# A change to a kernel

A Trainium2 kernel in raw Bass. Each change is traced through the code before it is run; then its result is given, and at the end why.

## The inputs

From the reference program:

~~~python
D_MODEL = 1024
BATCH = 1
SEQ = 1024
DEPTH = 1
D_MIX = D_MODEL
HEAD_DIM = 64
N_Q_HEADS = 8
N_KV_HEADS = 2
Q_PER_KV = N_Q_HEADS // N_KV_HEADS
D_ATTN = N_Q_HEADS * HEAD_DIM
D_CONV = D_MIX - D_ATTN
CONV_WIDTH = 31
WINDOW = 128
BLOCK = 128
N_BUCKETS = 32
MAX_EXACT = N_BUCKETS // 2
MAX_DISTANCE = 128
D_FF = int(math.ceil(8 * D_MODEL / 3 / 256) * 256)
EPS = 1e-6
D_Q = N_Q_HEADS * HEAD_DIM
D_KV = N_KV_HEADS * HEAD_DIM
D_IN = D_Q + 2 * D_KV + 2 * D_CONV
CHUNK = 64
Q_BLOCK = 128
MEM_LEN = 256
MLA_HEADS = 4
MLA_Q_RANK = 256
MLA_KV_RANK = 128
MLA_NOPE = 64
MLA_ROPE = 32
MLA_V = 128
ROPE_THETA = 10000.0
FOX_HEADS = 4
FOX_DIM = 64
CHK_HEADS = 4
CHK_DIM = 64
CHK_LEFT = 8
BAND = (CHK_LEFT + 1) * CHUNK
REL_MAX = 128
REL_SIZE = (CHUNK - 1) + REL_MAX + 1
A_WIDTH = MLA_HEADS * MLA_V
B_WIDTH = FOX_HEADS * FOX_DIM
C_WIDTH = CHK_HEADS * CHK_DIM
MIX_WIDTH = A_WIDTH + B_WIDTH + C_WIDTH
IN_WIDTH = sum(IN_SIZES)
CROSS_HEADS = 4
CROSS_DIM = 128
def setup_inputs(seed=0):
    out = dict(first_inputs(seed))
    for name, value in second_inputs(seed + 1).items():
        if name != "x":
            out[name + "_2"] = value
    return out
def setup_inputs(seed=0):
    import zlib
    import numpy as np
    out = dict(_drawn_inputs(seed))
    spreads = {}
    factors = {'attn_sinks': 8.0,
     'q_norm_2': 6.653,
     'norm_cross_2': 8.0,
     'norm_mem_2': 8.0,
     'norm_ffn_2': 2.757}
    for name, (base, spread) in spreads.items():
        noise = np.random.default_rng([zlib.crc32(name.encode()), seed]).standard_normal(out[name].shape)
        drawn = base * np.exp(spread * noise) if base else spread * noise
        out[name] = jnp.asarray(drawn.astype(out[name].dtype))
    for name, factor in factors.items():
        out[name] = (out[name] * factor).astype(out[name].dtype)
    return out
~~~

## The kernel

This version passes the check below. Parts that the changes do not touch are left out, as marked.

~~~python
import math
from contextlib import ExitStack
import numpy as np
import concourse.bass as bass
from concourse import mybir
F32 = mybir.dt.float32
F32R = mybir.dt.float32r
ACT = mybir.ActivationFunctionType
ALU = mybir.AluOpType
AX = mybir.AxisListType
S = 1024
D = 1024
# ... lines 13 to 18 left out
TAPS = 31
KB = 1024
RT = D ** -0.5
RING = 5
# ... lines 23 to 25 left out
        self.port, self.sem, self.step, self.n, self.at = port, sem, step, 0, {}
    def up(self, key):
        self.n += self.step
        self.at[key] = self.n
        if self.port is not None:
            self.port.newest = (self, key)
        return self.sem, self.step
# ... lines 33 to 35 left out
class Port:
# ... lines 37 to 41 left out
    def wait_ge(self, signal, key):
        if self.counting:
            return
        value = signal.at[key]
        if self.met.get(signal.sem.name, 0) < value:
            self.met[signal.sem.name] = value
            self.e.wait_ge(signal.sem, value)
# ... lines 49 to 54 left out
def constants():
    ident = np.eye(128, dtype=np.float32)
# ... lines 57 to 80 left out
def weight_chunks(I, t2):
    plan, first = [], {}
    def cols(w, c0, nk=8, n=128):
        src = w[:, c0:c0 + n].rearrange("(k p) c -> p k c", p=128)
        plan.append((nk * n, [(lambda s: s[:, 0:nk * n].rearrange("p (k c) -> p k c", k=nk), src)]))
    def rows(w, ks, ranges):
# ... lines 87 to 113 left out
        first[name] = len(plan)
# ... lines 115 to 158 left out
        src = I["w_uq_2"][0][k * 128:(k + 1) * 128, :].rearrange("p (h c) -> p h c", h=4)
        for a, b, at in ((0, 96, 0), (80, 96, 96), (64, 80, 112)):
# ... lines 161 to 177 left out
UNITS = [(0, "A11"), (1, "A11"), (0, "A12"), (1, "A12")]
# ... lines 179 to 188 left out
def build(nc, ctx, I, out_dram):
    BASE = 16512
    off = {"stage": BASE, "wh": BASE + 8 * KB, "wl": BASE + (8 + 4 * RING) * KB}
# ... lines 192 to 197 left out
    def sb(name, shape, at, dt=F32):
        return nc.alloc_sbuf_tensor_at(name, shape, dt, offset=at)
    def big(name, shape, kb, dt=F32):
        return sb(name, shape, off["big"] + int(kb * KB), dt)
    P = ctx.enter_context(nc.psum_tensor("P", [128, 8, 512], F32))
# ... lines 203 to 211 left out
    at = off["small"]
# ... lines 213 to 217 left out
    ident, nhalf, epsc, sinks, nsink = (smalls[n] for n in ("ident", "nhalf", "epsc", "sinks", "nsink"))
    stats, causal, fbias = smalls["stats"], smalls["causal"], smalls["fbias"]
    ra = smalls["ra"][:, :].rearrange("p (a b) -> p a b", a=2)
    PE, AC, DV, PL = Port(), Port(), Port(), Port()
    SP = Port()
    engines = (PE, AC, DV, PL)
    def signal(port, name, step=1):
        return Signal(port, ctx.enter_context(nc.semaphore(name)), step)
    def landing(name):
        return signal(None, name, 16)
    mm, tp, sc, pv = (signal(PE, "pe_" + n) for n in ("products", "transposes", "scores", "values"))
    wh, ah, cp, ex, sq, gl = (signal(AC, "act_" + n) for n in (
        "weight_hi", "rows_hi", "copies", "exps", "squares", "gates"))
    al, ev, xn, res, mx, sm, tap, zf, wd = (signal(DV, "dve_" + n) for n in (
        "rows_lo", "evacuated", "normed", "residual", "maxima", "small", "taps", "fills", "weight_lo"))
# ... lines 233 to 238 stand in the diff
    l_const, l_misc, l_b1, l_b2, l_mem, l_kv, l_gout, l_nar, l_fb, l_rq, l_xkv = (landing("l_" + n) for n in (
        "const", "misc", "b1", "b2", "mem", "kv", "gout", "nar", "fb", "rq", "xkv"))
    l_gb, l_xr, l_h, l_ff = ([landing(f"l_{n}{i}") for i in range(2)] for n in ("gb", "xr", "h", "ff"))
    l_stage = [landing(f"l_stage{i}") for i in range(4)]
    l_raw = [landing(f"l_raw{i}") for i in range(12)]
    l_xd = [landing(f"l_xd{i}") for i in range(2)]
    l_t2 = [landing(f"l_t2{i}") for i in range(2)]
    l_x0 = [landing(f"l_x0{i}") for i in range(6)]
    l_sk = [landing(f"l_sk{i}") for i in range(3)]
# ... lines 248 to 254 stand in the diff
                port.wait_ge(*other.stage_end[stage_name])
    h1, h2, h3, h4 = (nc.dram_tensor(n, (S, D), F32, kind="Internal").ap() for n in ("h1", "h2", "h3", "h4"))
    ff_dram = nc.dram_tensor("ff_rows", (HF, 128, 7 * 512), F32, kind="Internal").ap()
# ... lines 258 to 262 left out
    def col(at, n=1):
# ... lines 264 to 266 left out
    plan, first = weight_chunks(I, t2_dram)
# ... lines 268 to 288 left out
    for n in range(len(plan)):
# ... lines 290 to 293 left out
        if name is None and down_name is None:
            halves = [((None, n), [2 * (n % RING), 2 * (n % RING) + 1])]
        elif name and i == 0:
            halves = [((name, u), [(2 * (n % RING) + u) % (2 * RING)]) for u in range(len(UNITS))]
        elif down_name and j == 0:
            halves = [(("down", down_name, u), [(2 * (sevens[down_name] % RING) + 5 + u) % (2 * RING)])
                      for u in range(len(DOWN))]
        else:
            halves = []
# ... lines 303 to 311 left out
    def ring_free(port, user):
        for before in ring_before[user]:
            if before is not None and before[0] == "down":
                port.wait_ge(*down_done(*before[1:]))
            elif before is not None:
                name, i = before
                port.wait_ge(*(chunk_done.get(i, (mm, None)) if name is None else (mm, (name, UNITS[i]))))
# ... lines 319 to 336 left out
        before = slot_before[n]
# ... lines 338 to 345 left out
    def load_to(c):
        e = SP.e
        while loaded[0] < min(c + 1, len(plan)):
# ... lines 349 to 352 left out
            if down_name and 28 <= i < 39:
                SP.wait_ge(l_t2[(i - 28) % 2], (down_name, i - 28))
            for dst, src in plan[n][1]:
                e.dma_start(dst(stage[place(n)]), src).then_inc(*l_stage[place(n)].up(n))
            loaded[0] += 1
    def send_to(c):
        e = AC.e
        while sent[0] < min(c + 1, len(plan)):
            n = sent[0]
            if in_sevens(n)[0] is None and in_downs(n)[0] is None:
                AC.wait_ge(l_stage[place(n)], n)
                ring_free(AC, (None, n))
                e.activation(WH[n % RING][:, 0:plan[n][0]], stage[place(n)][:, 0:plan[n][0]], ACT.Copy).then_inc(*wh.up(n))
            sent[0] += 1
    def low_half(port, n, sig):
        w = plan[n][0]
        port.wait_ge(wh, n)
        port.e.tensor_tensor(WL[n % RING][:, 0:w], stage[place(n)][:, 0:w], WH[n % RING][:, 0:w].bitcast(F32),
                             ALU.subtract).then_inc(*sig.up(n))
# ... lines 372 to 377 left out
    def low_by_dve_to(c):
        while lowered_by_dve[0] <= c:
            if lowered_by_dve[0] in lows_by_dve:
                low_half(DV, lowered_by_dve[0], wd)
            lowered_by_dve[0] += 1
    held = {}
    def exp_table():
        AC.wait_ge(zf, "nhalf")
        AC.e.activation(smalls["warm"][:, 0:1], nhalf[:, 0:1], ACT.Exp)
    def claim(b, sig, key):
        if b in held:
            PE.wait_ge(*held[b])
        held[b] = (sig, key)
# ... lines 391 to 395 left out
    def transposes(src, n, key, banks, ready):
        e = PE.e
        for g in range(0, n, 4):
            b, w = banks[g // 4], min(4, n - g)
            claim(b, al, (key, g))
            PE.wait_ge(l_const, "ident")
# ... lines 402 to 405 left out
    def transposed_hi(n, key, banks, t, k0, free=()):
# ... lines 407 to 414 left out
    def transposed_lo(n, key, banks, t, k0):
        e = DV.e
        for g in range(0, n, 4):
            b, w = banks[g // 4], min(4, n - g)
            DV.wait_ge(ah, (key, g))
            e.tensor_tensor(AL[:, k0 + g:k0 + g + w, 128 * t:128 * t + 128],
                            P[:, b, 0:128 * w].rearrange("p (k c) -> p k c", k=w),
                            AH[:, k0 + g:k0 + g + w, 128 * t:128 * t + 128].bitcast(F32),
                            ALU.subtract).then_inc(*al.up((key, g)))
# ... lines 424 to 426 left out
    def columns_group(key, i, th, c, b, freed, rows, nk=8, last=1):
        claim(b, *freed)
        PE.wait_ge(*lows(c))
        wait_rows(PE, rows)
# ... lines 431 to 437 left out
    def columns_part(key, i, th, c, b, freed, rows, ks):
        if ks[0] == 0:
            claim(b, *freed)
            PE.wait_ge(*lows(c))
            wait_rows(PE, rows)
# ... lines 443 to 451 left out
    def inverse_root(v, r, key, *ready):
        for w in ready:
            PL.wait_ge(*w)
        PL.wait_ge(zf, "nhalf")
        n = v.shape[1]
        PL.e.tensor_tensor(r, v, nhalf[:, 0:n], ALU.pow).then_inc(*rs.up(key))
    def inverse_rms(s, more, v, r, key, *ready):
        for w in ready:
            PL.wait_ge(*w)
        PL.wait_ge(zf, "eps")
# ... lines 462 to 470 left out
    class Pass:
# ... lines 472 to 527 left out
        def sums_pool(self, t):
            if self.g_post is not None:
                s0, v0, s1, v1, r1 = norm_cols(self.p, t)[0:5]
# ... lines 531 to 558 left out
        def squares_act(self, t, free=()):
# ... lines 560 to 566 left out
            e.activation(self.xn_of(t)[:, :], HT[t % 2][:, :], ACT.Square, scale=RT, accum_out=s2).then_inc(
# ... lines 568 to 584 left out
        def store(self, t):
            cs = slice(512 if t == 3 else 0, 1024)
            SP.wait_ge(xn, ("final", t))
            SP.e.dma_start(out_dram[128 * t:128 * t + 128, cs], XN[t % 4][:, cs]).then_inc(*l_out[t % 4].up(t))
# ... lines 589 to 599 left out
        kk, at = {"B11": (k, 0), "B21": (4 + k, 0), "B22": (4 + k, 512), "T1": (k, 512)}[op]
        return AH[:, kk, at:at + 512], AL[:, kk, at:at + 512]
    class PairedPass(Pass):
# ... lines 603 to 606 left out
        def part(self, op, u):
# ... lines 608 to 639 left out
        def turn_act(self, u, banks):
# ... lines 641 to 644 left out
            for i, op in enumerate(("B11", "B21")):
                AC.wait_ge(cp, (self.name, op, u))
                AC.e.activation(self.part(op, u)[0], self.whole(op, u), ACT.Copy).then_inc(
                    *ah.up(((self.name, u), 4 * i)))
        def turn_dve(self, u, banks):
            for i, op in enumerate(("B11", "B21")):
                hi, lo = self.part(op, u)
                DV.wait_ge(ah, ((self.name, u), 4 * i))
                DV.e.tensor_tensor(lo, self.whole(op, u), hi.bitcast(F32), ALU.subtract).then_inc(
                    *al.up(((self.name, u), 4 * i)))
        def late_act(self, u):
            AC.wait_ge(tp, ((self.name, u + 4), 4))
            AC.wait_ge(mm, (self.name, 1, u + 4))
            AC.e.activation(self.part("B22", u)[0], self.bank(self.late_banks(u)[1]), ACT.Copy).then_inc(
                *ah.up((self.name, "B22", u)))
        def late_dve(self, u):
# ... lines 661 to 665 left out
            e.tensor_tensor(t1, b12, self.whole("B11", u), ALU.subtract).then_inc(*ev.up((self.name, "T1", u)))
            DV.wait_ge(ah, (self.name, "B22", u))
            DV.wait_ge(ev, (self.name, "T1", u))
            e.tensor_tensor(t2, b22, t1, ALU.subtract).then_inc(*ev.up((self.name, "T2", u)))
            hi, lo = self.part("B22", u)
            e.tensor_tensor(lo, b22, hi.bitcast(F32), ALU.subtract).then_inc(*al.up((self.name, "B22", u)))
        def third_dve(self, u):
            t3 = self.whole("T3", u)
            DV.wait_ge(ev, (self.name, "T2", u))
            DV.e.tensor_tensor(t3, self.whole("T2", u), t3, ALU.subtract).then_inc(*ev.up((self.name, "T3", u)))
        def fourth_dve(self, u):
            t4 = self.whole("T4", u)
            DV.wait_ge(ev, (self.name, "T2", u))
            DV.e.tensor_tensor(t4, t4, self.whole("T2", u), ALU.subtract).then_inc(*ev.up((self.name, "T4", u)))
        def upper_act(self, op, u):
# ... lines 681 to 685 left out
            AC.e.activation(self.part(op, u)[0], self.whole(op, u), ACT.Copy).then_inc(*ah.up((self.name, op, u)))
        def lower_dve(self, op, u):
            hi, lo = self.part(op, u)
            DV.wait_ge(ah, (self.name, op, u))
            DV.e.tensor_tensor(lo, self.whole(op, u), hi.bitcast(F32), ALU.subtract).then_inc(
# ... lines 691 to 697 left out
    def rows_pe(ps, base, orders, slot, ready, last_turn=None):
        name, c = ps.name, base
        for j in range(2):
# ... lines 701 to 703 left out
            def products(t, p, c, ii):
# ... lines 705 to 715 left out
            for p in range(0, body):
                PE.wait_ge(*lows(c + p // 2))
                for t in range(NT):
# ... lines 719 to 721 left out
                    if last_turn and j == 0 and p == 1 and t == NT - 1:
                        claim_tile(t)
                        products(t, 0, c, 0).then_inc(*mm.up((name, j, "p", 0)))
# ... lines 725 to 774 left out
    x0 = [big(f"x0_{i}", [128, 1024], kb) for i, kb in enumerate((56, 60, 64, 68, 80, 84))]
    n0 = [big(f"n0_{i}", [128, 1024], 4 * i) for i in range(4)]
    q1 = big("q1", [128, 4, 1024], 0)
    kp1 = big("kp1", [128, 4, 1024], 16)
    v1 = big("v1", [128, 8, 128], 32)
    hp = big("hp", [128, 4, 1054], 36)
# ... lines 781 to 787 stand in the diff
    cwt = big("cwt", [128, 4, 34], 86.5)
# ... lines 789 to 796 stand in the diff
            if t >= 6:
                SP.wait_ge(xn, ("x", t - 6))
            e.dma_start(x0[t % 6][:, :], I["x"][128 * t:128 * t + 128, :]).then_inc(*l_x0[t % 6].up(t))
        e.dma_start(ident[:, :], I["c_ident"]).then_inc(*l_const.up("ident"))
# ... lines 801 to 809 left out
        e.dma_start(cw[0:31, :], I["conv_dw"]).then_inc(*l_cw.up("taps"))
        for i, name in enumerate(("conv_dw_b", "conv_ln_g", "conv_ln_b")):
            e.dma_start(cw[31 + i:32 + i, :], I[name].rearrange("(a n) -> a n", a=1)).then_inc(*l_cw.up(name))
# ... lines 813 to 825 left out
    def table_stores():
        e = AC.e
        for i, (a, n) in enumerate(TABLES):
            AC.wait_ge(ev, ("table", i))
            sk, m, w = (sk1, 8, 384) if i == 0 else (sk2, 4, 768)
            e.dma_start(bass.AP(sk, a, [[16 * w, m], [w, 16], [1, n]]),
                        tables[i][:, :].unsqueeze(1).to_broadcast([m, 16, n])).then_inc(*l_sk[i].up("all"))
# ... lines 833 to 837 left out
    def mixer1_loads():
# ... lines 839 to 842 left out
        for i in range(3):
            SP.wait_ge(l_sk[i], "all")
        skewed_load(b1, sk1, 8, 384, 256, l_b1)
        load_to(first["mem_k"] + 2)
    def x_square(t):
        s = norm_cols(1, t)[5]
        AC.wait_ge(l_x0[t % 6], t)
        if t >= 4:
            AC.wait_ge(tp, (("x", t - 4), 4))
        AC.e.activation(n0[t % 4][:, :], x0[t % 6][:, :], ACT.Square, scale=RT, accum_out=s).then_inc(*sq.up(("x", t)))
# ... lines 853 to 858 left out
        DV.e.scalar_tensor_tensor(n0[t % 4][:, :], x0[t % 6][:, :], norm_cols(1, t)[7], GB[1][:, :], ALU.mult,
                                  ALU.mult).then_inc(*xn.up(("x", t)))
# ... lines 861 to 871 stand in the diff
    def u_quarter(i, half):
        c, b, cs = first["u"] + i, u_bank(0, i, 0), slice(256 * half, 256 * half + 256)
        if half == 0:
            claim(b, *((gl, ("u", 0, 0)) if i == 0 else (ev, ("u", 0, 0))))
# ... lines 876 to 883 left out
    def turn_unit_matrix(n):
        PE.wait_ge(l_const, "ident")
        for _ in range(n):
            PE.e.transpose(P[:, 7, 0:128], ident[:, :], ident[:, :])
    def tables_pe():
        e = PE.e
        PE.wait_ge(l_misc, "all")
        PE.wait_ge(zf, "ones")
        claim(TABLE_BANKS[0], ev, ("table", 0))
        e.matmul(P[0:8, TABLE_BANKS[0], 0:383], rb1[0:33, :], oh1[:, :], start=True, stop=True).then_inc(*mm.up(("table", 0)))
        for i in (1, 2):
# ... lines 895 to 897 left out
            e.matmul(P[0:4, TABLE_BANKS[i], 0:n], rb2b[:, :], oh2b[:, a:a + n], start=False, stop=True).then_inc(
                *mm.up(("table", i)))
    def tables_dve():
        for i, (a, n) in enumerate(TABLES):
            m = 8 if i == 0 else 4
            DV.wait_ge(mm, ("table", i))
            DV.e.tensor_scalar(tables[i][:, :], P[0:m, TABLE_BANKS[i], 0:n], -1.0, None, ALU.mult).then_inc(*ev.up(("table", i)))
    def mixer1_pe():
# ... lines 906 to 917 left out
        PE.wait_ge(l_cw, "conv_ln_b")
        claim(6, ev, "cwt")
        for c in range(4):
            ins = e.transpose(P[:, 6, 34 * c:34 * c + 34], cw[0:34, 128 * c:128 * c + 128], ident[0:34, 0:34])
        ins.then_inc(*tp.up("cwt"))
        u_quarter(1, 1)
        x_turn_pe(5)
        u_unit(1, 0, 0)
# ... lines 926 to 932 stand in the diff
        PE.ends("u0")
        for c in range(2, 4):
# ... lines 935 to 938 left out
        for i, name in enumerate(KVQ):
            for th in range(2):
# ... lines 941 to 1044 stand in the diff
        hi(0)
        send_to(0)
        hi(1)
        x_square(2)
        x_square(3)
        send_to(1)
# ... lines 1051 to 1054 left out
        send_to(2)
# ... lines 1056 to 1058 left out
        send_to(3)
        gate(0, 0)
        hi(5)
# ... lines 1062 to 1071 stand in the diff
            for th in range(2):
                if c == 2 and th == 0:
# ... lines 1074 to 1079 stand in the diff
            b = KVQ_BANKS[name][th]
            AC.wait_ge(mm, (name, 0, th))
            after(AC, "u0")
            cs = slice(512 * th, 512 * th + 512)
            if name == "k":
                for g in range(2):
                    for s_ in range(2):
                        ins = e.activation(kp1[64 * s_:64 * s_ + 64, 2 * g + s_, cs], P[64 * g:64 * g + 64, b, :], ACT.Copy)
            elif name == "v":
                ins = e.activation(v1t[:, cs], P[:, b, :], ACT.Copy)
            else:
                ins = e.activation(q1[:, int(name[1]), cs], P[:, b, :], ACT.Copy, scale=-0.125)
            ins.then_inc(*cp.up((name, th)))
        for i, name in enumerate(KVQ):
            for th in range(2):
# ... lines 1095 to 1110 stand in the diff
        e.memset(rb1[32:33, :], 1.0).then_inc(*zf.up("ones"))
        def lo(t):
            transposed_lo(8, ("x", t), X_BANKS[t], t, 0)
        def glu(c, th):
            DV.wait_ge(gl, ("u", c, th))
            DV.wait_ge(mm, (("u", c), 1, th))
            if c in SPLIT:
                e.tensor_tensor(hp_split[:, c, :, 15 + 256 * th:271 + 256 * th],
                                P[:, u_bank(c, 1, th), :].rearrange("p (n two) -> p two n", two=2),
                                SG[th][:, :].rearrange("p (n two) -> p two n", two=2), ALU.mult).then_inc(*ev.up(("u", c, th)))
            else:
                e.tensor_tensor(hp[:, c, 30 + 512 * th:542 + 512 * th], P[:, u_bank(c, 1, th), :], SG[th][:, :],
                                ALU.mult).then_inc(*ev.up(("u", c, th)))
# ... lines 1124 to 1135 left out
        DV.wait_ge(tp, "cwt")
        DV.wait_ge(xn, ("x", 5))
        e.tensor_copy(cwt[:, :, :], P[:, 6, 0:136].rearrange("p (c w) -> p c w", c=4)).then_inc(*ev.up("cwt"))
        e.memset(hp[:, 0, 0:30], 0.0)
        e.memset(hp_split[:, 1:4, :, 0:15], 0.0).then_inc(*zf.up("hp"))
        DV.wait_ge(ev, "cwt")
        e.tensor_copy(tap_sums[:, :, 0:1], cwt[:, :, 0:1])
        pairs_of_taps = cwt[:, :, 1:31].rearrange("p c (j two) -> p c two j", two=2)
        e.tensor_tensor(tap_sums[:, :, 1:16], pairs_of_taps[:, :, 0, :], pairs_of_taps[:, :, 1, :], ALU.add).then_inc(
            *tap.up("tap_sums"))
        x_norm(6)
        lo(4)
        x_norm(7)
        low_by_dve_to(3)
# ... lines 1150 to 1183 stand in the diff
    def mixer1_pool():
        x_root(0)
        x_root(1)
        low_to(0)
        for t in range(2, 8):
# ... lines 1189 to 1200 stand in the diff
    mem_sq = sb("mem_sq", [128, 1024], off["ah"] + 16 * KB)
    memx = [sb(f"memx{i}", [128, 1024], off["ah"] + (24 + 4 * i) * KB) for i in range(2)]
    gmem = sb("gmem", [128, 1024], off["al"] + 24 * KB)
    xk_out = sb("xk_out", [128, 4, 256], off["al"] + 28 * KB)
    xv_out = sb("xv_out", [128, 2, 512], off["ah"] + 24 * KB)
    yc1 = [big(f"yc1_{i}", [128, 512], 36 + 2 * i) for i in range(NT)]
# ... lines 1207 to 1213 stand in the diff
    def swa_steps():
        for i in range(N1 + 4):
            if 8 <= i <= 11:
# ... lines 1217 to 1231 left out
        at = 128 + 24 * (n % 3)
        return [col(at + 8 * i, 8) for i in range(3)]
    def conv_cols(tb):
        at = 280 + 10 * (tb % 4)
# ... lines 1236 to 1238 left out
    def mem_loads():
        e = SP.e
        after(SP, "q3")
# ... lines 1242 to 1245 left out
        for t in range(2):
            SP.wait_ge(cp, ("xv", t))
        e.dma_start(kv_dram[0], xk_out[:, :, :].rearrange("p a b -> p (a b)")).then_inc(*l_kv.up("k"))
# ... lines 1249 to 1254 stand in the diff
            claim(b, mx, ("swa", i))
            PE.wait_ge(cp, ("q%d" % g, 0 if n < 4 else 1))
            for th in range(2):
                PE.wait_ge(cp, ("k", th))
            PE.wait_ge(pz, "kp1")
            for j in range(2):
                ins = e.matmul(P[:, b, 256 * j:256 * j + W], q1[:, g, 128 * n:128 * n + 128],
                               kp1[:, 2 * (g // 2) + j, 128 * (n + 1) - W:128 * (n + 1)], start=True, stop=True)
            ins.then_inc(*sc.up(("swa", i)))
        def turns(i):
# ... lines 1265 to 1267 left out
            PE.wait_ge(nr, ("swa", i))
# ... lines 1269 to 1273 left out
        def values(i):
# ... lines 1275 to 1279 left out
            for gg in range(2):
                PE.wait_ge(cp, ("v1", gg))
            for kb in range(nb):
                for j in range(2):
                    ins = e.matmul(P[64 * j:64 * j + 64, b, 128 * g:128 * g + 128],
                                   v1[:, n + 1 - nb + kb, 64 * (g // 2):64 * (g // 2) + 64],
                                   pt1[i % 2][:, nb * j + kb, :], start=kb == 0, stop=kb == nb - 1)
            ins.then_inc(*pv.up(("swa", i)))
        def conv_rows(c, tb):
            at = 64 * (tb - tb % 2)
            if c in SPLIT:
                return acc_split[:, c, tb % 2, at:at + 128]
            return acc[:, c, :].rearrange("p (n two) -> p two n", two=2)[:, tb % 2, at:at + 128]
        def conv_turn(tb):
# ... lines 1294 to 1300 stand in the diff
        def mem_turn(i, g):
            b = SWA_BANK["mem", i, g]
            claim(b, al, ("mem", i, g))
            PE.wait_ge(xn, ("mem", i))
            for j in range(4):
                kk = 4 * g + j
                ins = e.transpose(P[:, b, 128 * j:128 * j + 128], memx[i][:, 128 * kk:128 * kk + 128], ident[:, :])
# ... lines 1308 to 1353 left out
    def swa_act():
# ... lines 1355 to 1362 left out
        def exps(i):
# ... lines 1364 to 1367 left out
            AC.wait_ge(pz, ("sink", i))
            for j in range(2):
                ins = e.activation(s[:, j, 0:W + 1], s[:, j, 0:W + 1], ACT.Exp, bias=nm[:, 2 * g + j:2 * g + j + 1],
                                   scale=-1.0, accum_out=rsum[:, 2 * g + j:2 * g + j + 1])
            ins.then_inc(*ex.up(("swa", i)))
        for i in range(N1 + 4):
# ... lines 1374 to 1383 left out
            for tb in conv_step(i - 3):
# ... lines 1385 to 1387 left out
                e.activation(yc1[tb][:, :], yc1[tb][:, :], ACT.Identity, bias=conv_cols(tb)[4],
                             scale=conv_cols(tb)[3]).then_inc(*cp.up(("yn", tb)))
# ... lines 1390 to 1392 left out
            if i in (5, 6):
# ... lines 1394 to 1397 left out
                e.activation(mem_sq[:, :], memx[k][:, :], ACT.Square, scale=RT, accum_out=mem_cols(k)[0]).then_inc(
# ... lines 1399 to 1417 left out
    def swa_dve():
# ... lines 1419 to 1425 left out
        def inverse_sums(i):
# ... lines 1427 to 1429 left out
            if i >= 12:
                DV.wait_ge(nr, ("swa", i - 12))
            e.reciprocal(rden[:, 2 * g:2 * g + 2], rsum[:, 2 * g:2 * g + 2]).then_inc(*sm.up(("swa_rden", i)))
        def maxima(i):
# ... lines 1434 to 1441 left out
            elif i < 2:
                DV.wait_ge(tp, ("v1", 1))
            for j in range(2):
                ins = e.tensor_tensor_reduce(out=s[:, j, 1:W + 1], in0=P[:, b, 256 * j:256 * j + W],
                                             in1=b1[:, 2 * g + j, 256 - W:256], scale=1.0,
# ... lines 1447 to 1449 left out
        def conv_stat(tb):
            bs, mv = conv_cols(tb)[0:2]
            DV.wait_ge(cp, ("yc", tb))
# ... lines 1453 to 1458 stand in the diff
            if 1 <= i <= N1:
                inverse_sums(i - 1)
            if i in LOW_AT and i > 15:
                low_by_dve_to(LOW_AT[i])
            if 9 <= i <= 12:
                k, g = (i - 9) // 2, (i - 9) % 2
                DV.wait_ge(ah, ("mem", k, g))
                e.tensor_tensor(ML[:, 4 * g:4 * g + 4, 128 * k:128 * k + 128],
                                P[:, SWA_BANK["mem", k, g], :].rearrange("p (k c) -> p k c", k=4),
                                MH[:, 4 * g:4 * g + 4, 128 * k:128 * k + 128].bitcast(F32),
                                ALU.subtract).then_inc(*al.up(("mem", k, g)))
# ... lines 1470 to 1479 left out
                                    ALU.add).then_inc(*ev.up(("yn", tb)))
            if i in (7, 8):
                k = i - 7
# ... lines 1483 to 1489 stand in the diff
                z_dve(0, i - N1 - 1)
        z_dve(0, 3)
        o_dve(7)
        DV.ends("swa")
    def swa_pool():
        def sink_column(i):
            if i < 2:
                PL.wait_ge(tp, ("v1", 1))
# ... lines 1498 to 1501 left out
            PL.e.tensor_copy(s1[i % 4][:, :, 0:1], nsink[:, 2 * g:2 * g + 2].unsqueeze(2)).then_inc(*pz.up(("sink", i)))
        def normalised(i):
            (n, g), W = swa[i], swa_width(i)
            p = s1[i % 4][:, :, 1:W + 1]
# ... lines 1506 to 1512 stand in the diff
            if i < N1 - 2:
                sink_column(i + 2)
# ... lines 1515 to 1521 left out
            for tb in conv_step(i - 1):
# ... lines 1523 to 1527 left out
                PL.e.tensor_tensor(d, epsc[:, 1:2], v, ALU.subtract).then_inc(*ro.up(("yc", tb)))
# ... lines 1529 to 1543 left out
    def z_act(th, c):
# ... lines 1545 to 1550 left out
        AC.e.activation(ZS[c][:, :], P[:, LN_BANKS[th][c], :], ACT.Silu, bias=cwt[:, c, 33:34],
                        scale=cwt[:, c, 32:33]).then_inc(*gl.up(("z", th, c)))
# ... lines 1553 to 1557 left out
    def z_dve(th, c):
# ... lines 1559 to 1565 left out
        DV.e.tensor_tensor(ZL[:, c, cs], ZS[c][:, :], ZH[:, c, cs].bitcast(F32), ALU.subtract).then_inc(
# ... lines 1567 to 1575 left out
        for th in range(2):
# ... lines 1577 to 1598 left out
        for th in range(2):
# ... lines 1600 to 1611 left out
    def pw_dve():
        e = DV.e
        for th in range(2):
            for m in range(4):
                cs = slice(512 * th, 512 * th + 512)
                DV.wait_ge(ah, ("pw", th, m))
                e.tensor_tensor(token_order(AL[:, 4 + m, cs]), conv_order(P[:, PW_BANKS[th][m], :]),
                                token_order(AH[:, 4 + m, cs].bitcast(F32)), ALU.subtract).then_inc(*al.up(("pw", th, m)))
# ... lines 1620 to 1638 left out
    def down_began(name):
        def began(port):
            port.wait_ge(mm, (name, (NF - 1, "S4")))
            port.wait_ge(wl, (name, (NF - 1, "S4")))
            for p in (HF - 2, HF - 1):
                port.wait_ge(l_ff[p % 2], (name, p, 2))
                port.wait_ge(l_t2[p % 2], (name, p))
            port.wait_ge(wd, (name, "d", DOWN_AT["S2", HF - 1]))
        return began
    class DownPass(Pass):
# ... lines 1649 to 1671 left out
        def junk_free(self, port, t):
            before = self.previous(t)
            if before is not None:
                port.wait_ge(*((l_out[before % 4], before) if self.new is None else (tp, ((self.name, before), 4))))
# ... lines 1676 to 1679 left out
        def square(self, t, key, cs, s):
            self.junk_free(AC, t)
            AC.e.activation(self.xn_of(t)[:, cs], CR[t][:, cs], ACT.Square, scale=RT, accum_out=s).then_inc(
# ... lines 1683 to 1720 left out
        def first_square_pool(self, t):
            s, v = norm_cols(self.p, t)[0:2]
            PL.wait_ge(zf, "eps")
# ... lines 1724 to 1911 left out
    ES = {u: sb(f"es{i}", [128, 512], off["extra"] + 2 * KB * i) for i, u in enumerate(EARLY_SUMS)}
    ES[2, "S2"] = ES[0, "S2"]
    class Ffn:
# ... lines 1915 to 1924 left out
        def halves(self, m, op):
# ... lines 1926 to 2084 left out
        def silu(self, m, b):
            dst = self.block(m, b)
# ... lines 2087 to 2249 left out
        def sums(self, m, op):
# ... lines 2251 to 2253 left out
            def times(b, src):
# ... lines 2255 to 2260 left out
                dst = self.block(m, b)
# ... lines 2262 to 2561 left out
        at = 326 + 8 * (i % 4)
        return col(at, 4), col(at + 4, 4)
    def head_cols(x):
        at = 358 + 2 * (x % 4)
# ... lines 2566 to 2573 left out
    class Heads:
# ... lines 2575 to 2579 left out
        def pt(self, x, g, w):
# ... lines 2581 to 2702 left out
        def copy_turned(self, port, x):
            nb = self.view(x)[0] // 128
            for g in range(0, nb, 4):
# ... lines 2706 to 2712 left out
                dst = self.pt(x, g, w)
                src = P[:, turn_at[(self.kind, x, g)], 0:128 * w].rearrange("p (k c) -> p k c", c=128)
                if port is DV:
                    port.e.tensor_copy(dst, src).then_inc(*ev.up((self.kind, "pt", x, g)))
# ... lines 2717 to 2720 left out
        def act(self):
            e = AC.e
            self.began(AC)
            for it in range(self.steps()):
# ... lines 2725 to 2731 left out
                if it < self.n:
                    i, h = self.at(it)
                    W, _, src = self.view(it)
                    dst = self.probs[it % 3][:, 0:W]
# ... lines 2736 to 2741 left out
                    e.activation(dst, dst if self.biased else src, ACT.Exp, bias=head_cols(it)[0],
                                 scale=-1.0 if self.biased else 1.0, accum_out=head_rows(i)[0][:, h:h + 1]).then_inc(*ex.up((self.kind, it)))
# ... lines 2744 to 2834 left out
    fk2 = [sb(f"fk2_{i}", [128, 1024], off["extra"] + 4 * KB * i, F32R) for i in range(3)] + [big("fk2_3", [128, 1024], 4, F32R)]
# ... lines 2836 to 2842 left out
    def token_group(key, base, per, width, bank, freed, rows, between=None, tiles=range(NT)):
# ... lines 2844 to 2880 left out
        for th in (1, 0):
# ... lines 2882 to 2955 left out
        for th in (1, 0):
# ... lines 2957 to 2969 left out
    class Chunked(Heads):
# ... lines 2971 to 2975 left out
        pairs_out = [sb(f"po2_{i}", [128, 128], off["extra"] + 3 * KB + 512 * i) for i in range(2)]
        def pt(self, x, g, w):
# ... lines 2978 to 3002 left out
        def maximum(self, x):
            W, _, src = self.view(x)
            dst, bias = self.probs[x % 3][:, 0:W], b2[:, x % 4, 640 - W:640]
            if W > 512:
                dst, bias = (v_.rearrange("p (a n) -> p a n", a=2) for v_ in (dst, bias))
# ... lines 3008 to 3046 left out
        at = 378 + 6 * (t % 4)
# ... lines 3048 to 3109 left out
        for th in range(2):
# ... lines 3111 to 3260 left out
    class Fox(Heads):
# ... lines 3262 to 3274 left out
        def pt(self, x, g, w):
# ... lines 3276 to 3429 left out
        src = P[:, mla_bank(name, x, th), :]
        key, cs = ((name, x) if name == "mv" else (name, x, th)), slice(512 * th, 512 * th + 512)
# ... lines 3432 to 3473 left out
        probs = [sb(f"p4_{i}", [128, 1024], off["extra"] + 4 * KB * i) for i in range(3)]
# ... lines 3475 to 3558 left out
    def xq_pe():
        c = first["xq"]
        behind = {(0, 0): wo_pass.last_turns[:1], (1, 0): wo_pass.last_turns[1:]}
        for m, th in XQ_ORDER:
# ... lines 3563 to 3566 left out
    def xq_act():
        e = AC.e
        c = first["xq"]
        def queries(m, th):
            AC.wait_ge(mm, ("xq", m, th))
            after(AC, "wo")
            e.activation(xq[:, m, 512 * th:512 * th + 512], P[:, xq_bank(m, th), :], ACT.Copy,
                         scale=128 ** -0.5).then_inc(*cp.up(("xq", m, th)))
# ... lines 3575 to 3596 left out
    class Cross(Fox):
# ... lines 3598 to 3600 left out
        pt, maximum, turns_by_dve, before_last_turn = Heads.pt, Heads.maximum, Heads.turns_by_dve, Heads.before_last_turn
# ... lines 3602 to 3793 left out
~~~

## The check

Each version is built for the chip and then run in the instruction-level simulator with its race detector on. The run must end, and the outputs must be finite and agree with the reference within bounds. A version can fail by a data race, a semaphore race, a deadlock, NaN or inf, wrong values, a read of memory that it has not written, or a refusal by the build. The simulator fills memory that was never written with NaN and refuses most reads of bytes that still belong to an earlier tile. The race detector takes semaphore waits and drains, with what follows from them, as order. Queue order serves between TensorE's matmuls and transposes, except in the row-tile case below; on another engine it does not order a compute instruction's write after an earlier compute instruction's read, whatever the distance. It also counts as data races, when nothing orders them, two engines on one PSUM bank and 32-partition quadrant, reads included; two matmuls from different row tiles of one tiling mode into one bank and quadrant; and two Pool instructions in which different Q7 cores both read or both write the same 16 partitions, the cores being counted from each operand's start partition. A wait on an engine's compute instruction covers its earlier compute instructions. Most reads of SBUF or PSUM bytes last written under another tensor's name are refused, padding included.

## Change 1, to the kernel above

~~~diff
--- before.py
+++ after.py
@@ -233,6 +233,8 @@
     wl, rs, ro, pz = (signal(PL, "pool_" + n) for n in ("weight_lo", "inverse_roots", "rope", "fills"))
     ws = signal(PL, "pool_weight_sums")
     su = signal(DV, "dve_weight_sums")
+    ep = signal(AC, "act_tap_products")
+    pt = signal(PL, "pool_taps")
     nr = signal(PL, "pool_normalised")
     l_cw = landing("l_cw")
     l_last = landing("l_last")
@@ -248,7 +250,7 @@
     l_out = [landing(f"l_out{i}") for i in range(4)]
     signals = [mm, tp, sc, pv, wh, ah, cp, ex, sq, gl, al, ev, xn, res, mx, sm, tap, zf, wd, wl, rs, ro, pz, ws, l_const,
                l_misc, l_b1, l_b2, l_mem, l_kv, l_gout, l_nar, l_fb, l_rq, l_xkv, *l_stage, *l_gb, *l_xr, *l_h,
-               *l_x0, l_cw, l_last, *l_sk, *l_out, *l_ff, *l_raw, *l_t2, *l_xd, su, nr]
+               *l_x0, l_cw, l_last, *l_sk, *l_out, *l_ff, *l_raw, *l_t2, *l_xd, su, ep, pt, nr]
     def after(port, stage_name):
         for other in engines:
             if stage_name in other.stage_end:
@@ -781,7 +783,7 @@
     acc = big("acc", [128, 4, 1024], 52.5)
     b1 = big("b1", [128, 8, 256], 68.5)
     s1 = [big(f"s1_{i}", [128, 2, 257], 76.5 + 2.5 * i) for i in range(2)] + [
-        sb(f"s1_{i}", [128, 2, 257], off["extra"] + 10592 + 2080 * (i - 2)) for i in (2, 3)]
+        sb(f"s1_{i}", [128, 2, 257], off["extra"] + 256 + 8 * KB + 2080 * (i - 2)) for i in (2, 3)]
     v1t = big("v1t", [128, 1024], 76.5)
     pt1 = [big(f"pt1_{i}", [128, 4, 128], 82.5 + 2 * i) for i in range(2)]
     tables = [big(f"table{i}", [m, n], kb) for i, (m, n, kb) in enumerate(((8, 383, 72), (4, 512, 73.5), (4, 255, 35)))]
@@ -789,8 +791,8 @@
     hp_split = hp[:, :, :].rearrange("p c (two n) -> p c two n", two=2)
     acc_split = acc[:, :, :].rearrange("p c (two n) -> p c two n", two=2)
     SPLIT = (1, 2, 3)
-    odd_taps = {c: sb(f"odd_taps{c}", [128, 513], off["extra"] + 2080 * i) for i, c in enumerate(SPLIT)}
-    tap_sums = sb("tap_sums", [128, 4, 16], off["extra"] + 2080 * len(SPLIT))
+    tap_sums = sb("tap_sums", [128, 4, 16], off["extra"])
+    tap_products = [sb(f"tap_product{i}", [128, 512], off["extra"] + 256 + 2 * KB * i) for i in range(2)]
     def input_loads():
         e = SP.e
         def row(t):
@@ -861,11 +863,12 @@
     def x_turn_pe(t):
         transposes(n0[t % 4], 8, ("x", t), X_BANKS[t], (xn, ("x", t)))
     def u_bank(c, i, th):
-        return (((0, 1), (4, 5)), ((6, 7), (0, 1)), ((4, 5), (6, 7)), ((0, 1), (2, 3)))[c][th][i]
-    TABLE_BANKS = (2, 3, 6)
-    FIRST_HALVES = 23
+        return (((0, 1), (4, 5)), ((6, 7), (0, 1)), ((4, 5), (6, 7)), ((0, 1), (4, 5)))[c][th][i]
+    TABLE_BANKS = (6, 7, 0)
+    GATE_AFTER = {(1, 0): 0, (2, 0): 1, (3, 0): 2, (0, 1): 1, (2, 1): 0, (3, 1): 2}
     KVQ = ("k", "v", "q0", "q1", "q2", "q3")
-    KVQ_BANKS = {"k": (4, 5), "v": (6, 7), "q0": (0, 1), "q1": (4, 5), "q2": (6, 7), "q3": (2, 3)}
+    KVQ_BANKS = {"k": (6, 7), "v": (0, 1), "q0": (4, 5), "q1": (6, 7), "q2": (0, 1), "q3": (4, 5)}
+    TAP_BANKS = (2, 3)
     def u_unit(c, i, th):
         freed = (gl, ("u", c, th)) if i == 0 else (ev, ("u", c, th))
         columns_group(("u", c), i, th, first["u"] + 2 * c + i, u_bank(c, i, th), freed, rows_of("x", th))
@@ -926,7 +929,7 @@
         x_turn_pe(6)
         x_turn_pe(7)
         u_unit(1, 1, 0)
-        for c in range(2):
+        for c in (1, 0):
             for i in range(2):
                 u_unit(c, i, 1)
         tables_pe()
@@ -941,104 +944,117 @@
                 columns_group(name, 0, th, c + i, KVQ_BANKS[name][th], (cp, (name, th)), rows_of("x", th))
             if name == "q0":
                 for g in range(2):
-                    claim(2 + g, cp, ("v1", g))
+                    claim(g, cp, ("v1", g))
                     for th in range(2):
                         PE.wait_ge(cp, ("v", th))
                     for j in range(4):
                         t = 4 * g + j
-                        ins = e.transpose(P[:, 2 + g, 128 * j:128 * j + 128], v1t[:, 128 * t:128 * t + 128], ident[:, :])
+                        ins = e.transpose(P[:, g, 128 * j:128 * j + 128], v1t[:, 128 * t:128 * t + 128], ident[:, :])
                     ins.then_inc(*tp.up(("v1", g)))
         PE.ends("q3")
-    taps, last_tap, split_last = [], {}, {}
+    taps, last_tap, products, pool_taps = [], {}, [], []
     def in_turn(first, second):
         mixed, first, second = [], list(first), list(second)
         while first or second:
             mixed += first[0:1] + second[0:1]
             del first[0:1], second[0:1]
         return mixed
-    def split_ops(c):
-        return in_turn([("even", c, j) for j in range(16)], [("odd", c, j) for j in range(1, 16)]) + [
-            (name, c, 0) for name in ("both", "rows", "first")] + [("sum", c, j) for j in range(16)]
     def add_taps(c):
-        if c in SPLIT:
-            taps[:] = in_turn(taps, split_ops(c))
-        else:
-            taps[:] = in_turn(taps, [(c, w, 512, 1024) for w in range(FIRST_HALVES)] + [
-                (c, w, 0, 1024) for w in range(FIRST_HALVES, TAPS)])
-    def split_op(name, c, j):
+        taps.extend(in_turn([("even", c, j) for j in range(16)], [("odd", c, j) for j in range(1, 16)]) + [
+            (name, c, 0) for name in ("rows", "edge", "first", "both")] + [("sum", c, j) for j in range(16)] + [("out", c, 0)])
+    def split_tap(name, c, j):
         e = DV.e
         x_even, x_odd, y_even, y_odd = hp_split[:, c, 0, :], hp_split[:, c, 1, :], acc_split[:, c, 0, :], acc_split[:, c, 1, :]
-        t_odd, bias = odd_taps[c], cwt[:, c, 31:32]
+        even, odd = (P[:, b, :] for b in TAP_BANKS)
+        bias = cwt[:, c, 31:32]
         def behind(*names):
             for n in names:
-                if (n, c) in split_last:
-                    DV.wait_ge(tap, split_last[n, c])
-        if j == (1 if name == "odd" else 0) and name in ("even", "odd"):
+                if (n, c) in last_tap:
+                    DV.wait_ge(tap, last_tap[n, c])
+        if (name, j) in (("even", 0), ("odd", 1)):
             for th in range(2):
                 DV.wait_ge(ev, ("u", c, th))
             DV.wait_ge(ev, "cwt")
             DV.wait_ge(zf, "hp")
+            if c - 1 in SPLIT:
+                DV.wait_ge(tap, ("out", c - 1, 0))
         if name == "even":
             w = cwt[:, c, 2 * j:2 * j + 1]
             if j == 0:
-                ins = e.tensor_scalar(y_even, x_even[:, 0:512], w, None, ALU.mult)
+                ins = e.tensor_scalar(even, x_even[:, 0:512], w, None, ALU.mult)
             else:
                 behind("even")
-                ins = e.scalar_tensor_tensor(y_even, x_even[:, j:j + 512], w, y_even, ALU.mult, ALU.add)
+                ins = e.scalar_tensor_tensor(even, x_even[:, j:j + 512], w, even, ALU.mult, ALU.add)
         elif name == "odd":
-            w, src = cwt[:, c, 2 * j - 1:2 * j], x_odd[:, j - 1:j + 512]
+            w, src = cwt[:, c, 2 * j - 1:2 * j], x_odd[:, j:j + 512]
             if j == 1:
-                ins = e.tensor_scalar(t_odd[:, :], src, w, None, ALU.mult)
+                ins = e.tensor_scalar(odd, src, w, None, ALU.mult)
             else:
                 behind("odd")
-                ins = e.scalar_tensor_tensor(t_odd[:, :], src, w, t_odd[:, :], ALU.mult, ALU.add)
+                ins = e.scalar_tensor_tensor(y_odd if j == 15 else odd, src, w, odd, ALU.mult, ALU.add)
+        elif name == "rows":
+            behind("even", "odd")
+            ins = e.tensor_tensor(x_even, x_even, x_odd, ALU.add)
+        elif name == "edge":
+            ins = e.tensor_scalar(y_even[:, 0:1], even[:, 0:1], bias, None, ALU.add)
+        elif name == "first":
+            ins = e.scalar_tensor_tensor(y_even[:, 1:512], even[:, 1:512], bias, y_odd[:, 0:511], ALU.add, ALU.add)
         elif name == "both":
-            behind("even", "odd")
-            ins = e.scalar_tensor_tensor(y_odd, y_even, bias, t_odd[:, 1:513], ALU.subtract, ALU.add)
-        elif name == "rows":
-            behind("even")
-            ins = e.tensor_tensor(x_even, x_even, x_odd, ALU.add)
-        elif name == "first":
-            behind("both")
-            ins = e.scalar_tensor_tensor(y_even, y_even, bias, t_odd[:, 0:512], ALU.add, ALU.add)
+            ins = e.scalar_tensor_tensor(odd, even, bias, y_odd, ALU.subtract, ALU.add)
+        elif name == "sum":
+            part = (odd, even)[j % 2]
+            DV.wait_ge(tap, "tap_sums")
+            behind("both", "rows")
+            if j >= 2:
+                DV.wait_ge(tap, ("sum", c, j - 2))
+            w = tap_sums[:, c, j:j + 1]
+            if j == 1:
+                ins = e.tensor_scalar(part, x_even[:, 1:513], w, None, ALU.mult)
+            else:
+                ins = e.scalar_tensor_tensor(y_odd if j == 14 else part, x_even[:, j:j + 512], w, part, ALU.mult,
+                                             ALU.add if j else ALU.subtract)
         else:
-            behind("both", "rows", "sum")
-            DV.wait_ge(tap, "tap_sums")
-            ins = e.scalar_tensor_tensor(y_odd, x_even[:, j:j + 512], tap_sums[:, c, j:j + 1], y_odd, ALU.mult,
-                                         ALU.add if j else ALU.subtract)
+            behind("sum")
+            ins = e.tensor_tensor(y_odd, even, y_odd, ALU.add)
         ins.then_inc(*tap.up((name, c, j)))
-        split_last[name, c] = (name, c, j)
-    def one_tap(c, w, a, b):
-        e = DV.e
-        src, dst = hp[:, c, w + a:w + b], acc[:, c, a:b]
-        key = (c, w) if b - a == 1024 else (c, w, a)
-        if w == 0:
-            for th in range(a // 512, b // 512):
-                DV.wait_ge(ev, ("u", c, th))
-            DV.wait_ge(ev, "cwt")
-            DV.wait_ge(zf, "hp")
-            e.tensor_scalar(dst, src, cwt[:, c, 0:1], cwt[:, c, 31:32], ALU.mult, ALU.add).then_inc(*tap.up(key))
-        else:
-            DV.wait_ge(tap, last_tap[c])
-            e.scalar_tensor_tensor(dst, src, cwt[:, c, w:w + 1], dst, ALU.mult, ALU.add).then_inc(*tap.up(key))
-        last_tap[c] = key
-    def some_taps(halves):
-        while taps and halves > 0:
-            op = taps.pop(0)
-            if len(op) == 3:
-                split_op(*op)
-                halves -= 1.1
+        last_tap[name, c] = (name, c, j)
+    def some_taps(n):
+        while taps and n > 0:
+            split_tap(*taps.pop(0))
+            n -= 1
+    def tap_columns(th, w=0):
+        return slice(512 * th + w, 512 * th + w + 512)
+    def some_products(n):
+        while products and n > 0:
+            th, w = products.pop(0)
+            if w == 0:
+                AC.wait_ge(ev, ("u", 0, th))
+                AC.wait_ge(ev, "cwt")
+                AC.wait_ge(zf, "hp")
+                AC.e.activation(acc[:, 0, tap_columns(th)], hp[:, 0, tap_columns(th)], ACT.Identity, bias=cwt[:, 0, 31:32],
+                                scale=cwt[:, 0, 0:1]).then_inc(*ep.up((th, 0)))
             else:
-                one_tap(*op)
-                halves -= (op[3] - op[2]) // 512
+                k = 30 * th + w - 1
+                if k >= 2:
+                    AC.wait_ge(pt, (k - 2) // 30 * 100 + (k - 2) % 30 + 1)
+                AC.e.activation(tap_products[k % 2][:, :], hp[:, 0, tap_columns(th, w)], ACT.Copy,
+                                scale=cwt[:, 0, w:w + 1]).then_inc(*ep.up((th, w)))
+            n -= 1
+    def pool_tap(th, w):
+        PL.wait_ge(ep, (th, w))
+        if w > 1:
+            PL.wait_ge(pt, 100 * th + w - 1)
+        PL.e.tensor_tensor(acc[:, 0, tap_columns(th)], acc[:, 0, tap_columns(th)],
+                           tap_products[(30 * th + w - 1) % 2][:, :], ALU.add).then_inc(*pt.up(100 * th + w))
     def mixer1_act():
         e = AC.e
+        del products[:]
         def hi(t):
             transposed_hi(8, ("x", t), X_BANKS[t], t, 0)
         def gate(c, th):
             AC.wait_ge(mm, (("u", c), 0, th))
-            if c:
-                AC.wait_ge(ev, ("u", c - 1, th))
+            if (c, th) in GATE_AFTER:
+                AC.wait_ge(ev, ("u", GATE_AFTER[c, th], th))
             e.activation(SG[th][:, :], P[:, u_bank(c, 0, th), :], ACT.Sigmoid).then_inc(*gl.up(("u", c, th)))
         x_square(0)
         x_square(1)
@@ -1062,10 +1078,14 @@
         send_to(4)
         hi(6)
         hi(7)
+        products.extend((th, w) for th in range(2) for w in range(TAPS))
+        some_products(4)
         gate(1, 0)
+        some_products(7)
+        gate(1, 1)
+        send_to(5)
+        some_products(8)
         gate(0, 1)
-        send_to(5)
-        gate(1, 1)
         send_to(6)
         AC.ends("u0")
         for c in range(2, 4):
@@ -1074,6 +1094,7 @@
                     table_stores()
                 gate(c, th)
                 send_to(2 * c + 3 + th)
+                some_products(8)
         c = first["kvq"]
         exp_table()
         def kv_copy(name, th):
@@ -1095,16 +1116,17 @@
                 kv_copy(name, th)
                 if th == 0:
                     send_to(c + i + 3)
+                some_products(4)
             if name == "q0":
                 for g in range(2):
                     AC.wait_ge(tp, ("v1", g))
-                    e.activation(v1[:, 4 * g:4 * g + 4, :], P[:, 2 + g, :].rearrange("p (t d) -> p t d", t=4),
+                    e.activation(v1[:, 4 * g:4 * g + 4, :], P[:, g, :].rearrange("p (t d) -> p t d", t=4),
                                  ACT.Copy).then_inc(*cp.up(("v1", g)))
         AC.ends("q3")
     def mixer1_dve():
         e = DV.e
         del taps[:]
-        split_last.clear()
+        last_tap.clear()
         e.memset(epsc[:, 0:1], EPS)
         e.memset(epsc[:, 1:2], 0.0).then_inc(*zf.up("eps"))
         e.memset(nhalf[:, :], -0.5).then_inc(*zf.up("nhalf"))
@@ -1150,34 +1172,28 @@
         glu(0, 0)
         lo(5)
         low_by_dve_to(4)
-        taps.extend((0, w, 0, 512) for w in range(FIRST_HALVES))
-        some_taps(6)
         lo(6)
         lo(7)
-        some_taps(3)
         glu(1, 0)
-        some_taps(FIRST_HALVES - 9)
+        glu(1, 1)
+        low_by_dve_to(5)
+        add_taps(1)
+        some_taps(12)
         glu(0, 1)
-        low_by_dve_to(5)
-        add_taps(0)
-        some_taps(14)
-        glu(1, 1)
         low_by_dve_to(6)
         tables_dve()
         DV.wait_ge(l_misc, "all")
         e.tensor_scalar(nsink[:, :], sinks[:, :], -1.0, None, ALU.mult).then_inc(*sm.up("nsink"))
         DV.ends("u0")
-        add_taps(1)
-        some_taps(6)
         for c in range(2, 4):
             for th in range(2):
-                some_taps(6)
+                some_taps(8)
                 glu(c, th)
                 low_by_dve_to(2 * c + 3 + th)
-                some_taps(8)
+                some_taps(5)
             add_taps(c)
         for i in range(6):
-            some_taps(16 if i < 5 else 6)
+            some_taps(15 if i < 5 else 12)
             if i < 5:
                 low_by_dve_to(first["kvq"] + i + 3)
         DV.ends("q3")
@@ -1189,12 +1205,16 @@
             x_root(t)
         low_to(4)
         PL.ends("u0")
+        for th in range(2):
+            for w in range(1, TAPS):
+                pool_tap(th, w)
         after(PL, "u0")
         for g in range(2):
             for s_ in range(2):
                 z = 64 * (1 - s_)
                 ins = PL.e.memset(kp1[z:z + 64, 2 * g + s_, :], 0.0)
         ins.then_inc(*pz.up("kp1"))
+        PL.wait_ge(pz, "kp1")
         PL.ends("q3")
     MH = sb("mh", [128, 8, 256], off["ah"] + 16 * KB, F32R)
     ML = sb("ml", [128, 8, 256], off["al"] + 16 * KB, F32R)
@@ -1207,7 +1227,6 @@
     swa = [(n, g) for n in range(NT) for g in range(4)]
     N1 = len(swa)
     conv_at = (21, 22, 23, 24, 25, 26, 27, 28)
-    TAPS_AT = {12: 2, 13: 3, 14: 4, **dict.fromkeys(range(15, 21), 5)}
     NORM_BY_DVE = 5
     def conv_step(i):
         return [tb for tb, at in enumerate(conv_at) if at == i]
@@ -1249,6 +1268,8 @@
         e.dma_start(kv_dram[1], xv_out[:, :, :].rearrange("p a b -> p (a b)")).then_inc(*l_kv.up("all"))
     def swa_pe():
         e = PE.e
+        for b in TAP_BANKS:
+            held[b] = (tap, ("out", SPLIT[-1], 0))
         def scores(i):
             n, g = swa[i]
             W, b = swa_width(i), i % 2
@@ -1294,7 +1315,7 @@
             b = SWA_BANK["yc", tb]
             claim(b, cp, ("yc", tb))
             for c in range(4):
-                PE.wait_ge(tap, ("sum", c, 15) if c in SPLIT else (c, TAPS - 1))
+                PE.wait_ge(*((tap, ("out", c, 0)) if c in SPLIT else (pt, 100 + TAPS - 1)))
             for c in range(4):
                 ins = e.transpose(P[:, b, 128 * c:128 * c + 128], conv_rows(c, tb), ident[:, :])
             ins.then_inc(*tp.up(("yc", tb)))
@@ -1453,6 +1474,7 @@
             e.bn_stats(bs, yc1[tb][:, :]).then_inc(*sm.up(("bn", tb)))
             DV.wait_ge(sm, ("bn", tb))
             e.bn_aggr(mv, bs).then_inc(*sm.up(("mv", tb)))
+        some_taps(len(taps))
         for i in range(N1 + 4):
             if i < N1:
                 maxima(i)
@@ -1483,7 +1505,6 @@
                 DV.wait_ge(rs, ("mem", k))
                 e.scalar_tensor_tensor(memx[k][:, :], memx[k][:, :], mem_cols(k)[2], gmem[:, :], ALU.mult,
                                        ALU.mult).then_inc(*xn.up(("mem", k)))
-            some_taps(2 * len(taps) if i == max(TAPS_AT) else TAPS_AT.get(i, 0))
             if i in LOW_AT and i <= 15:
                 low_by_dve_to(LOW_AT[i])
             if i > N1:
@@ -1506,7 +1527,6 @@
             PL.wait_ge(sm, ("swa_rden", i))
             PL.e.tensor_tensor(p, p, swa_rows(n)[2][:, 2 * g:2 * g + 2].unsqueeze(2).to_broadcast([128, 2, W]),
                                ALU.mult).then_inc(*nr.up(("swa", i)))
-        PL.wait_ge(pz, "kp1")
         for i in range(2):
             sink_column(i)
         for i in range(N1 + 4):
~~~

### Trace

1. The hunks in order.
- New semaphores `ep` (ScalarE) and `pt` (Pool), added to `signals`.
- `s1_2`, `s1_3` move to extra+8448.
- `odd_taps` go; `tap_sums` moves to extra+0; two `tap_products` at extra+256.
- `u_bank(3,·,1)` becomes 4,5; tables 6,7,0; new `KVQ_BANKS`; `GATE_AFTER`; `TAP_BANKS` = 2,3.
- PE runs the th=1 units as c=1, then c=0; the `v1` transposes use banks 0,1.
- `split_tap` accumulates in banks 2,3; channel 0 becomes ScalarE products plus Pool adds.
- `mixer1_act` interleaves `some_products`; `mixer1_dve` gets new tap counts.
- `mixer1_pool` runs 60 `pool_tap` before the `kp1` memsets, and takes over `PL.wait_ge(pz, "kp1")` from `swa_pool`.
- `swa_pe` sets `held[2]`, `held[3]`; `conv_turn` waits on `("out", c, 0)` or `pt` 130; `swa_dve` drains the taps first.

2. Space in `extra`. `tap_sums` takes 0..256, the products 256..4352, `s1_2` and `s1_3` 8448..12608. These are disjoint and end below the old 14752. The place of `SG` is left out.

3. Counts. Products: 2×31 = 62 entries; ScalarE issues 4+7+8 = 19, then 4×8 = 51, then 4 per `kv_copy`, finishing after the copy of ("v", 0). Taps: 31+4+16+1 = 52 per channel, 156 in all. VectorE issues 12, 4×13 = 52 and 72, which makes 136; the last 20 go at the start of `swa_dve`. Channel 2 starts at entry 53 and channel 3 at entry 105, each after its `glu(c, 1)`.

4. Product ring. Is `tap_products[k % 2]` overwritten too early? k=2 waits `pt` key 1, the add that read slot 0. k=30 (th=1, w=1) waits key 29, k=31 key 30, k=32 key 101, k=59 key 128. Each is the add of k−2. `pool_tap` waits `ep (th, w)`, which covers the `Identity` write `(th, 0)`, and waits `pt` of w−1 for its own read-modify-write of `acc`. The reads `hp[:, 0, w:w+512]` at th=0 end at column 542, where `glu(0, 1)` begins to write. The ring holds.

5. `acc` over `x0`. `acc[:, 0]` spans 52.5..56.5 KB, so its th=1 half overlaps `x0_0` (row tile 6). The write waits `ev ("u", 0, 1)`, which stands after `x_norm(6)` on VectorE and so covers that read. The wait chain from `x_square(6)` to `x_norm(6)` is in left-out lines.

6. Taps in PSUM. The Trainium skill, "PSUM — Partial Sum Buffer", allows VectorE one tensor input from PSUM and 4-byte writes. `even`/`odd`/`sum` read one bank, "both" reads `even` and `y_odd` (SBUF), "out" reads `even` and `y_odd`: all legal, all fp32. Ordering on VectorE:
- First write of banks 2,3: `DV.wait_ge(ev, ("u", 1, th))` covers the earlier `lo(7)`; `X_BANKS` is left out.
- "rows" waits even 15, the last of the 31, which also serves "edge", "first" and "both".
- Sum 1 overwrites `even` after `behind("both", "rows")`; sum 14 overwrites `y_odd` after the same wait; sum j waits j−2.
- "out" waits sum 15; the next channel waits `("out", c - 1, 0)`.
Apart from the `x_turn_pe` transposes, whose `X_BANKS` is left out, no printed PE write of mixer 1 targets banks 2,3 any more, and `held[b]` guards the first claim in `swa_pe`.

7. Values. The new `odd[n]` equals the old `t_odd[n+1]`. So `y_even[n] = even[n] + bias + y_odd[n-1]` for n ≥ 1 matches. For n=0 the old term read `x_odd[0..14]`, which `hp_split[:, 1:4, :, 0:15]` zeroes, so "edge" is right to omit it. "both" gives (even − bias) + `t_odd[1:513]`; sum 0 subtracts it; the even-j and odd-j partial sums meet in "out". The last read, `x_even[15:527]`, fits 527 columns. The arithmetic is unchanged.

8. Banks and gates. PE order: u(1,·,0) in 6,7; u(1,·,1) in 0,1; u(0,·,1) in 4,5; tables in 6,7,0; then 4,5 / 6,7 / 0,1 / 4,5; k in 6,7; v in 0,1; `v1` in 0,1 after `cp ("v", th)`; q2 claims 0,1 behind `cp ("v1", g)`. `SG[1]` is written by gates (1,1), (0,1), (2,1), (3,1), and `GATE_AFTER` names the preceding reader each time: 1, 0, 2. Can a cycle form? The fourth product waits `pt` 1; Pool reaches it after `low_to(4)`, which needs at most `send_to(4)`, issued before the products. Product (1,0) is entry 32, after `gate(0, 1)`. No cycle appears.

9. Neighbours on Pool. The queue now reads: `PL.ends("u0")`, 60 adds, `after(PL, "u0")`, four memsets, `PL.wait_ge(pz, "kp1")`. The first memset has s_=0, z=64: `memset(kp1[64:128, 0, :], 0.0)`. Counted from its start partition, core 0 writes partitions 64..79, and cores 1..3 write 80..127. The add before it, `pool_tap(1, 30)`, writes `acc[:, 0, 512:1024]` from partition 0, so core 4 writes partitions 64..79. Is the add finished before the memset starts?
- Inside `pool_tap(1, 30)` the last wait is `pt` key 129, for the add before it. Key 130 is waited only by PE in `conv_turn`, later.
- `after(PL, "u0")` waits on each engine's end of "u0". Pool's own end was recorded before the adds. The ends of PE, ScalarE and VectorE cannot follow add 130: its product is issued after `AC.ends("u0")` and behind the `after(AC, "u0")` in `kv_copy`.
- In the old code `PL.ends("u0")` stood directly before `after(PL, "u0")`, and `engines` includes `PL`, so the memsets followed every earlier Pool instruction by a wait. The inserted loop falls between those two lines.
The Trainium skill, "GPSIMD Engine Reference", warns that consecutive Pool instructions are no barrier between the Q7 cores. The check counts two Pool instructions in which different cores write the same 16 partitions. The bytes differ (`acc` at 54.5 KB, `kp1` at 16 KB), but the rule is stated by partitions, and `PL.wait_ge(pz, "kp1")` guards exactly such a pair on the other side: the memsets against `sink_column`, which writes `s1`, not `kp1`. The pair add 130 / first memset has no such wait: an unordered pair.

10. The moved wait. `PL.wait_ge(pz, "kp1")` still precedes `sink_column(0)` on the Pool queue, and since it waits on the last memset it covers add 130 for everything later. It comes too late for step 9.

11. Weighing. The operands, counts, rings, banks and arithmetic close on printed lines. The one open fault is step 9, which stands in the program text on every schedule: `pool_tap(1, 30)` and `memset(kp1[64:128, 0, :])` write partitions 64..127 from different Q7 cores with no wait between them. The doubt is whether the detector also demands overlapping bytes; if so the version would likely pass. The forecast is a data race on Pool near the end of mixer 1.

Verdict before the run: it fails with a data race (chance of passing: 17 in 100).

### Result

The version failed with a data race.

~~~text
RaceCondition: Serialization hazard (Pool instruction with Q7 core 4 writing SBUF partitions 64-79 then Pool instruction with Q7 core 0 writing SBUF partitions 64-79): the earlier instruction is Pool instruction #82 and engine Pool is only synchronized with Pool instructions through #81 when the current instruction issues; two Q7 cores both reading, or both writing, the same 16 SBUF partitions at the same time can corrupt data and hang the Pool engine (seen on trn2 hardware). Make the Pool engine wait for the earlier instruction's completion before it issues the current one.
Earlier instruction:
I-21668 :  PL TensorTensor wait:S[pool_taps]>=59 out=[dt.float32@acc_135_set+512:[[4096, 128], [1, 512]]] in=[dt.float32@acc_135_set+512:[[4096, 128], [1, 512]], dt.float32@tap_product1_150_set:[[512, 128], [1, 512]]] op=AluOpType.add  update:S[pool_taps]++1
Current instruction:
I-21673 :  PL Memset wait:S[pool_inverse_roots]>=16 out=[dt.float32@kp1_132_set+262144:[[4096, 64], [1, 1024]]] mode=Const constant=0 
~~~

## Trying a fix

Step 9 found it. #82 is add 130 on `acc`: core 4, partitions 64-79. The current instruction is the first `kp1` memset: core 0, the same partitions. Pool's order reaches only #81, add 129. A wait on `pt` key 130 must stand between loop and memsets.

~~~diff
--- before.py
+++ after.py
@@ -1209,4 +1209,5 @@
             for w in range(1, TAPS):
                 pool_tap(th, w)
+        PL.wait_ge(pt, 100 + TAPS - 1)
         after(PL, "u0")
         for g in range(2):
~~~

Key 130 is the sixtieth increment of `pt`, made by the add just before the wait, so Pool orders the add before all four memsets. No new cycle arises: that add depends on ScalarE products and not on `kp1`. The existing wait on `pz` still separates the memsets from `sink_column`. What remains is a fault that the race hid, for instance the left-out place of `SG` against the moved `s1_2`, or a bank table in swa. Chance of passing: 83 in 100.

The patched version passed the check.

The run confirms the cause: with the wait on key 130 before the memsets no race is reported, and no second fault shows. The patch cures the fault and keeps the whole change. It gives up only the overlap of the last add with the first memset. The forecast's doubt about `SG` rested on left-out lines. No other printed place needs the same wait; the patched version was not run on a chip.

## Why change 1 failed

The rule comes from the check: two Q7 cores must not both read, or both write, the same 16 partitions unordered, even in different tensors. Before the change `after(PL, "u0")` directly followed `PL.ends("u0")`, so the memsets waited for the Pool work before them.

The message reports corruption and hangs seen on trn2 hardware. This kernel was not run on a chip.

The trace in hindsight. The forecast was right, and by the right cause; step 9 decided it. Step 3 miscounts the taps: 5 × 15 + 12 is 87, not 72, so VectorE issues 151 of the 156 in mixer 1, and 5, not 20, are left for the start of `swa_dve`. The verdict does not rest on this.

The result settles the doubt of step 11: the detector does not need overlapping bytes. Step 9 inferred what the left-out `ends` records, and the memset's printed wait, on a semaphore that the adds do not raise, bears that out. Steps 2, 5 and 6 rested on left-out lines (`SG`, the `x_norm` waits, `X_BANKS`). The patched version passes with those places unchanged. The trace named no second fault.

To carry over. When new Pool instructions are inserted between a stage's end mark and the wait on that mark, check each later Pool instruction that has an operand with another start partition. Where different Q7 cores would both read, or both write, the same 16 partitions in it and in an inserted instruction, a wait or an explicit drain must order it behind that instruction, even when the tensors differ.
